# Memory attention in both layers: score and value products moved from fp32 operands to split high/low float32r operands, with new buffers, semaphores and pipeline steps

A Trainium2 kernel in raw Bass, reviewed for correctness before it was run.

## The reference

~~~python
import jax, jax.numpy as jnp
from jax import lax
import numpy as np
D_MODEL = 1024
BATCH = 1
SEQ = 512
DEPTH = 2
N_MIXERS = 2
MEM_LEN = 256
EPS = 1e-6
HG_HEADS = 8
HG_DIM = D_MODEL // HG_HEADS
HG_WIDTH = HG_HEADS * HG_DIM
HG_CHUNK = 64
GM_CHUNK = 128
GM_GROUPS = 8
GM_WIDTH = 2 * D_MODEL
GM_GROUP_DIM = GM_WIDTH // GM_GROUPS
XA_HEADS = 4
XA_DIM = D_MODEL // XA_HEADS
XA_WIDTH = XA_HEADS * XA_DIM
D_FF = 2816
N_HGRN = (DEPTH + 1) // 2
N_GMLP = DEPTH // 2
HG_IN = 4 * HG_WIDTH + XA_WIDTH
GM_IN = 2 * GM_WIDTH + XA_WIDTH
kernel_name = "hybrid_hgrn2_gmlp_memory_macaron"
def rmsnorm(x, g):
    xf = x.astype(jnp.float32)
    y = xf * lax.rsqrt(jnp.mean(xf * xf, axis=-1, keepdims=True) + EPS)
    return (y * g.astype(jnp.float32)).astype(x.dtype)
def layernorm(x, g, b):
    xf = x.astype(jnp.float32)
    mu = jnp.mean(xf, axis=-1, keepdims=True)
    xc = xf - mu
    y = xc * lax.rsqrt(jnp.mean(xc * xc, axis=-1, keepdims=True) + EPS)
    return (y * g.astype(jnp.float32) + b.astype(jnp.float32)).astype(x.dtype)
def swiglu_ffn(h, w_in, w_out):
    gate, up = jnp.split(h @ w_in, 2, axis=-1)
    return (jax.nn.silu(gate) * up) @ w_out
def memory_attention(zq, mem_k, mem_v):
    B, T, _ = zq.shape
    q = zq.reshape(B, T, XA_HEADS, XA_DIM)
    s = jnp.einsum('bthd,bmhd->bhtm', q, mem_k).astype(jnp.float32) * (XA_DIM ** -0.5)
    p = jax.nn.softmax(s, axis=-1).astype(mem_v.dtype)
    o = jnp.einsum('bhtm,bmhd->bthd', p, mem_v)
    return o.reshape(B, T, XA_WIDTH)
def hgrn2_recurrence(q, k, v, log_f):
    B, T, H, Dk = q.shape
    Dv = v.shape[-1]
    n = T // HG_CHUNK
    def to_chunks(a):
        return a.reshape(B, n, HG_CHUNK, H, a.shape[-1]).transpose(1, 0, 3, 2, 4)
    qc, kc, vc, lc = to_chunks(q), to_chunks(k), to_chunks(v), to_chunks(log_f)
    causal = jnp.tril(jnp.ones((HG_CHUNK, HG_CHUNK), dtype=bool))
    def step(S, inp):
        qn, kn, vn, ln = inp
        b = jnp.cumsum(ln, axis=2)
        b_last = b[:, :, -1:, :]
        q_dec = qn * jnp.exp(b)
        k_inv = kn * jnp.exp(-b)
        a = jnp.einsum('bhtk,bhsk->bhts', q_dec, k_inv)
        a = jnp.where(causal, a, 0.0)
        o = jnp.einsum('bhts,bhsv->bhtv', a, vn) + jnp.einsum('bhtk,bhkv->bhtv', q_dec, S)
        S_new = jnp.exp(b_last[:, :, 0, :])[..., None] * S + jnp.einsum(
            'bhsk,bhsv->bhkv', kn * jnp.exp(b_last - b), vn)
        return S_new, o
    S0 = jnp.zeros((B, H, Dk, Dv), jnp.float32)
    _, o = lax.scan(step, S0, (qc, kc, vc, lc))
    return o.transpose(1, 0, 3, 2, 4).reshape(B, T, H, Dv)
def hgrn2_mixer(zq, zf, zi, zg, lb, gnorm_g):
    B, T, _ = zq.shape
    shp = (B, T, HG_HEADS, HG_DIM)
    q = jax.nn.silu(zq.astype(jnp.float32)).reshape(shp)
    lbh = lb.astype(jnp.float32).reshape(HG_HEADS, HG_DIM)
    f = lbh + (1.0 - lbh) * jax.nn.sigmoid(zf.astype(jnp.float32).reshape(shp))
    k = 1.0 - f
    v = zi.astype(jnp.float32).reshape(shp)
    o = hgrn2_recurrence(q, k, v, jnp.log(f))
    o = rmsnorm(o, gnorm_g) * jax.nn.silu(zg.astype(jnp.float32).reshape(shp))
    return o.reshape(B, T, HG_WIDTH).astype(zq.dtype)
def chunked_spatial_gating(zu, zv, ln_g, ln_b, w_s, b_s):
    B, T, _ = zu.shape
    n = T // GM_CHUNK
    u = jax.nn.gelu(zu, approximate=False)
    v = layernorm(jax.nn.gelu(zv, approximate=False), ln_g, ln_b)
    vc = v.reshape(B, n, GM_CHUNK, GM_GROUPS, GM_GROUP_DIM)
    causal = jnp.tril(jnp.ones((GM_CHUNK, GM_CHUNK), dtype=bool))
    w = jnp.where(causal[None], w_s, 0.0).astype(v.dtype)
    mixed = jnp.einsum('gts,bnsgc->bntgc', w, vc) + b_s.T.astype(v.dtype)[None, None, :, :, None]
    return u * mixed.reshape(B, T, GM_WIDTH)
def setup_inputs(seed: int = 0) -> dict:
    key = jax.random.key(seed)
    ks = iter(jax.random.split(key, 32))
    def nrm(shape, scale):
        return jax.random.normal(next(ks), shape, jnp.float32) * scale
    def gain(shape):
        return 1.0 + nrm(shape, 0.05)
    return {
        "x": nrm((BATCH, SEQ, D_MODEL), 1.0),
        "mem": nrm((BATCH, MEM_LEN, D_MODEL), 1.0),
        "mem_norm": gain((D_MODEL,)),
        "lb_logits": nrm((DEPTH + 1, HG_WIDTH), 0.1),
        "ffn1_norm": gain((DEPTH, D_MODEL)),
        "ffn1_w_in": nrm((DEPTH, D_MODEL, 2 * D_FF), D_MODEL ** -0.5),
        "ffn1_w_out": nrm((DEPTH, D_FF, D_MODEL), D_FF ** -0.5),
        "mix_norm": gain((DEPTH, D_MODEL)),
        "mem_w_kv": nrm((DEPTH, D_MODEL, 2 * XA_WIDTH), D_MODEL ** -0.5),
        "hgrn_w_in": nrm((N_HGRN, D_MODEL, HG_IN), D_MODEL ** -0.5),
        "hgrn_gnorm": gain((N_HGRN, HG_DIM)),
        "hgrn_w_out": nrm((N_HGRN, HG_WIDTH + XA_WIDTH, D_MODEL), (HG_WIDTH + XA_WIDTH) ** -0.5),
        "gmlp_w_in": nrm((N_GMLP, D_MODEL, GM_IN), D_MODEL ** -0.5),
        "gmlp_ln_g": gain((N_GMLP, GM_WIDTH)),
        "gmlp_ln_b": nrm((N_GMLP, GM_WIDTH), 0.02),
        "gmlp_w_s": nrm((N_GMLP, GM_GROUPS, GM_CHUNK, GM_CHUNK), GM_CHUNK ** -0.5),
        "gmlp_b_s": 1.0 + nrm((N_GMLP, GM_GROUPS, GM_CHUNK), 0.1),
        "gmlp_w_out": nrm((N_GMLP, GM_WIDTH + XA_WIDTH, D_MODEL), (GM_WIDTH + XA_WIDTH) ** -0.5),
        "ffn2_norm": gain((DEPTH, D_MODEL)),
        "ffn2_w_in": nrm((DEPTH, D_MODEL, 2 * D_FF), D_MODEL ** -0.5),
        "ffn2_w_out": nrm((DEPTH, D_FF, D_MODEL), D_FF ** -0.5),
        "final_norm": gain((D_MODEL,)),
    }
def reference(x, mem, mem_norm, lb_logits, ffn1_norm, ffn1_w_in, ffn1_w_out, mix_norm, mem_w_kv,
              hgrn_w_in, hgrn_gnorm, hgrn_w_out, gmlp_w_in, gmlp_ln_g, gmlp_ln_b, gmlp_w_s, gmlp_b_s,
              gmlp_w_out, ffn2_norm, ffn2_w_in, ffn2_w_out, final_norm):
    B, T, _ = x.shape
    M = mem.shape[1]
    mem_n = rmsnorm(mem, mem_norm)
    lower_bounds = jnp.cumsum(jax.nn.softmax(lb_logits.astype(jnp.float32), axis=0), axis=0)
    for i in range(DEPTH):
        x = x + 0.5 * swiglu_ffn(rmsnorm(x, ffn1_norm[i]), ffn1_w_in[i], ffn1_w_out[i])
        h = rmsnorm(x, mix_norm[i])
        mk, mv = jnp.split(mem_n @ mem_w_kv[i], 2, axis=-1)
        mk = mk.reshape(B, M, XA_HEADS, XA_DIM)
        mv = mv.reshape(B, M, XA_HEADS, XA_DIM)
        j = i // N_MIXERS
        if i % N_MIXERS == 0:
            z = h @ hgrn_w_in[j]
            zq, zf, zi, zg, zx = jnp.split(z, [HG_WIDTH, 2 * HG_WIDTH, 3 * HG_WIDTH, 4 * HG_WIDTH], axis=-1)
            o_mix = hgrn2_mixer(zq, zf, zi, zg, lower_bounds[i], hgrn_gnorm[j])
            w_out = hgrn_w_out[j]
        else:
            z = h @ gmlp_w_in[j]
            zu, zv, zx = jnp.split(z, [GM_WIDTH, 2 * GM_WIDTH], axis=-1)
            o_mix = chunked_spatial_gating(zu, zv, gmlp_ln_g[j], gmlp_ln_b[j], gmlp_w_s[j], gmlp_b_s[j])
            w_out = gmlp_w_out[j]
        o_mem = memory_attention(zx, mk, mv)
        x = x + jnp.concatenate([o_mix, o_mem], axis=-1) @ w_out
        x = x + 0.5 * swiglu_ffn(rmsnorm(x, ffn2_norm[i]), ffn2_w_in[i], ffn2_w_out[i])
    return rmsnorm(x, final_norm)
_drawn_inputs = setup_inputs
def setup_inputs(seed=0):
    import zlib
    import numpy as np
    out = dict(_drawn_inputs(seed))
    spreads = {}
    factors = {'mem_norm': 8.0,
     'lb_logits': 49.357,
     'gmlp_ln_g': 18.53,
     'gmlp_ln_b': 46.871,
     'hgrn_gnorm': 5.54,
     'gmlp_b_s': 6.622,
     'ffn2_norm': 6.035}
    for name, (base, spread) in spreads.items():
        noise = np.random.default_rng([zlib.crc32(name.encode()), seed]).standard_normal(out[name].shape)
        drawn = base * np.exp(spread * noise) if base else spread * noise
        out[name] = __import__('jax').numpy.asarray(drawn.astype(out[name].dtype))
    for name, factor in factors.items():
        out[name] = (out[name] * factor).astype(out[name].dtype)
    return out
~~~

## The kernel before

This version passed the check below.

Parts that the change does not touch are left out, as marked.

~~~python
from contextlib import ExitStack
import numpy as np
import concourse.bass as bass
from concourse import mybir
from concourse.alu_op_type import AluOpType as ALU
F32 = mybir.dt.float32
F32R = mybir.dt.float32r
I32 = mybir.dt.int32
ACT = mybir.ActivationFunctionType
AX_X = mybir.AxisListType.X
P = 128
EPS = 1e-6
D = 1024
DB = D // P
T = 512
MEM = 256
MB = MEM // P
FF = 2816
FB = FF // P
HEADS = 8
CHUNK = 64
NCH = T // CHUNK
TB = T // P
GW = 2048
GB = GW // P
GROUPS = 8
XH = 4
XSCALE = 256 ** -0.5
KU = 8
KV_SHIFT = 16
LANES = 4
VECTORS = (("mem_norm", DB), ("ffn1_norm", 2 * DB), ("mix_norm", 2 * DB), ("ffn2_norm", 2 * DB),
           ("lb_logits", 3 * DB), ("hgrn_gnorm", 1), ("gmlp_ln_g", GB), ("gmlp_ln_b", GB))
ROWS = {}
# ... lines 35 to 38 left out
NROWS = _at
assert NROWS <= P
class Phase:
    quad = 0
    group = 0
    def __init__(self, units, groups):
        self.q0, self.g0 = Phase.quad, Phase.group
        self.units, self.groups = units, groups
# ... lines 47 to 51 left out
def hybrid_trunk(nc, a, out):
# ... lines 53 to 59 left out
    LAST = len(phases) - 1
    HALF = LANES * P
    FINAL_LANES = 2 * (FB // 2)
# ... lines 63 to 69 left out
    OUT_ROWS = {"ffn_out": [(0, 0, 8), (8, 8, 8), (16, 16, FB - 16)],
                "hgrn_out": [(8, 16, 8), (0, 0, 8)],
                "gmlp_out": [(16, 16, 8), (0, 0, 8), (8, 8, 8)]}
    GAINS = [ROWS["ffn1_norm"], ROWS["mix_norm"], ROWS["ffn2_norm"],
             ROWS["ffn1_norm"] + DB, ROWS["mix_norm"] + DB, ROWS["ffn2_norm"] + DB]
    k_scratch = nc.dram_tensor("k_scratch", (16, P, MEM), F32).ap()
    v_scratch = nc.dram_tensor("v_scratch", (16, P, MEM), F32).ap()
    KV_QUADS = ("k", "k", "v", "v", "k", "k", "v", "v")
    def kv_turn_of(it):
        return KV_QUADS[:it].count(KV_QUADS[it])
    with ExitStack() as ctx:
        def sb(name, shape, dt=F32):
            return ctx.enter_context(nc.sbuf_tensor(name, shape, dt))
        sems = {}
        def sem(name):
            if name not in sems:
                sems[name] = ctx.enter_context(nc.semaphore(name))
# ... lines 87 to 92 left out
        with nc.sbuf_tensor("raw", [P, LANES * KU * P + P], F32) as raw:
# ... lines 94 to 100 left out
        with nc.sbuf_tensor("sq_parts", [P, 2, T], F32R) as sq_parts:
# ... lines 102 to 106 left out
        with nc.sbuf_tensor("h_hi", [P, DB, T], F32R) as h_hi, nc.sbuf_tensor("h_lo", [P, DB, T], F32R) as h_lo:
# ... lines 108 to 110 left out
        with nc.sbuf_tensor("act_hi", [P, 24, T], F32R) as act_hi, nc.sbuf_tensor("act_lo", [P, 24, T], F32R) as act_lo:
            pass
        work = sb("work", [P, 48, T])
        ones_r = sb("ones_r", [P, P], F32R)
        vecs = sb("vecs", [P, NROWS])
        acc = [ctx.enter_context(nc.psum_tensor(f"acc{i}", [P, T], F32)) for i in range(LANES)]
        mix = [ctx.enter_context(nc.psum_tensor(f"mix{i}", [P, T], F32)) for i in range(4)]
        sq_sum, sq_one = sq[:, 0, :], sq[:, 1, :]
        mem_hi = act_hi[:, 0:4, :].rearrange("p b (k m) -> p (b k) m", k=2)
        mem_lo = act_lo[:, 0:4, :].rearrange("p b (k m) -> p (b k) m", k=2)
        mem_raw = work[:, 40:44, :].rearrange("p b t -> p (b t)").rearrange("p (mb c) -> p mb c", mb=MB)
        mem_junk = work[:, 36:38, :].rearrange("p b t -> p (b t)")
        x_raw = work[:, 16:24, :].rearrange("p b t -> p (b t)").rearrange("p (tb c) -> p tb c", tb=TB)
        vec_rows = work[:, 38, 0:P]
        def f32(ap):
            return ap.bitcast(F32)
        def loop(eng, lo, hi, body):
            if hi - lo == 1:
                body(lo)
            else:
                with eng.Fori(lo, hi) as it:
                    body(it)
        def stand_alone(eng):
            eng.sem_inc(sem("wait_passed"), 1)
        def ahead(q, j):
            return (q, j + 2) if j + 2 < LANES else (q + 1, j - 2)
        def blocks_ahead(kind, r, g):
# ... lines 138 to 149 left out
        class Final:
            def __init__(self, phase):
                self.ph = phase
                self.gain = bs_all[:].rearrange("p g t -> p (g t)")
                self.part, self.whole, self.rstd = small[:, 44:48], small[:, 68:72], small[:, 72:76]
            def at(self, lane):
                return self.ph.q0 + lane // LANES, lane % LANES
            def rows(self, tb, half):
# ... lines 158 to 170 left out
            def tensor(self, pe, n_ffn):
                for lane in range(FINAL_LANES):
# ... lines 173 to 181 left out
                    for tb in range(TB):
                        bank, toks = (acc, mix)[half][tb][:], slice(tb * P, (tb + 1) * P)
                        if half == 0 and i == 0:
                            pe.wait_ge(acc_read, self.ph.g0 - LANES + tb + 1)
                        for kk in range(2):
                            k = 2 * i + kk
# ... lines 188 to 211 left out
            def first_gained(self, dve, tb):
                dve.wait_ge(sem("rows_squared"), TB)
                if tb == 0:
                    dve.wait_ge(sem("final_gain_loaded"), 16)
                    dve.tensor_scalar(self.part, self.part, 1.0 / D, EPS, ALU.mult, ALU.add).then_inc(sem("part_ready"), 1)
                dve.tensor_tensor(self.rows(tb, 0), self.rows(tb, 0), self.gain[:, 0:HALF], ALU.mult).then_inc(
                    sem("first_gained"), 1)
            def root(self, act, tb):
                act.wait_ge(sem("rows_squared"), TB + tb + 1)
                act.activation(self.rstd[:, tb:tb + 1], self.whole[:, tb:tb + 1], ACT.Sqrt, scale=1.0 / D,
                               bias=self.part[:, tb:tb + 1]).then_inc(sem("final_std"), 1)
            def second_scaled(self, dve, tb):
                r = self.rstd[:, tb:tb + 1]
# ... lines 225 to 229 left out
            def first_scaled(self, act, tb):
                act.wait_ge(sem("final_rstd"), tb + 1)
                act.activation(self.rows(tb, 0), self.rows(tb, 0), ACT.Copy,
                               scale=self.rstd[:, tb:tb + 1]).then_inc(sem("rows_by_scalar"), 1)
            def vector(self, dve, lo):
                for lane in range(FINAL_LANES):
# ... lines 236 to 248 left out
            def scalar(self, act, hi):
                act.preload_act_table(ACT.Sqrt)
                for lane in range(FINAL_LANES):
                    if 1 <= lane <= DB:
                        act.wait_ge(sem("x_back"), lane)
                        act.activation(out_rows[:, :, (lane - 1) * P:lane * P],
                                       mix[(lane - 1) % 2][:].rearrange("p (tb c) -> p tb c", tb=TB),
                                       ACT.Copy).then_inc(sem("x_by_token"), 1)
                    behind = lane - FB // 2
                    if behind in (1, 2):
# ... lines 259 to 271 left out
                pool.wait_ge(sem("mixed_ready"), GB)
                pool.dma_start(self.gain, a["final_norm"].rearrange("(o c) -> o c", o=1).to_broadcast([P, D])).then_inc(
                    sem("final_gain_loaded"), 16)
            def store(self, sp):
                out_v = out[0].rearrange("(tb p) c -> p tb c", p=P)
                for tb in range(TB):
                    for half, done in ((0, "rows_by_scalar"), (1, "rows_by_vector")):
                        sp.wait_ge(sem(done), tb + 1)
                        sp.dma_start(out_v[:, tb, HALF * half:HALF * (half + 1)], self.rows(tb, half)).then_inc(
                            sem("stored"), 16)
                sp.wait_ge(sem("stored"), 16 * 2 * TB)
        class Attention:
            def __init__(self, layer, phase, kv_at, tmp_at):
                self.layer, self.ph = layer, phase
                self.kT = work[:, kv_at:kv_at + 4, :].rearrange("p b (k m) -> p (b k) m", k=2)
                self.v = work[:, kv_at + 4:kv_at + 8, :].rearrange("p h (mb c) -> p h mb c", mb=MB)
                self.qT = work[:, tmp_at:tmp_at + 4, :]
                self.p = work[:, tmp_at + 4:tmp_at + 6, :].rearrange("p b (k m) -> p (b k) m", k=2)
                self.pT = work[:, tmp_at + 6:tmp_at + 8, :]
            def load(self, pool):
                pool.wait_ge(unit_done, LANES * self.ph.q0)
                for j in range(LANES):
                    pool.wait_ge(sem(f"k_stored{j}"), 16 * 4)
                    pool.wait_ge(sem(f"mv_stored{j}"), 16 * 4)
                b = DB * self.layer
                pool.dma_start(self.kT, k_scratch[b:b + DB].rearrange("b p m -> p b m")).then_inc(sem("kv_loaded"), 16)
                pool.dma_start(self.v.rearrange("p h mb c -> p (h mb) c"),
                               v_scratch[b:b + DB].rearrange("b p c -> p b c")).then_inc(sem("kv_loaded"), 16)
            def tensor(self, pe, s):
                if s % 2 == 0 and 0 <= (s - 4) // 2 < XH and s >= 4:
                    h = (s - 4) // 2
                    n = XH * self.layer + h
                    pe.wait_ge(sem("pT_ready"), 2 * (n + 1))
                    for dv in range(2):
                        for mb in range(MB):
                            m = pe.matmul(mix[2 + dv][:], self.v[:, h, mb, dv * P:(dv + 1) * P], self.pT[:, mb, :],
                                          start=(mb == 0), stop=(mb == MB - 1))
                    m.then_inc(sem("pv_done"), 1)
                if s % 2 == 0 and s >= 2 and (s - 2) // 2 < XH:
                    h = (s - 2) // 2
                    n = XH * self.layer + h
                    if h == 0:
                        pe.wait_ge(sem("kv_loaded"), 32 * (self.layer + 1))
                    pe.wait_ge(acc_read, self.ph.g0 + 2 * h + 2)
                    if n:
                        pe.wait_ge(sem("exp_done"), TB * n)
                    for tb in range(TB):
                        for d in range(2):
                            m = pe.matmul(mix[tb // 2][:, (tb % 2) * MEM:(tb % 2 + 1) * MEM],
                                          self.qT[:, 2 * (h % 2) + d, tb * P:(tb + 1) * P],
                                          self.kT[:, 2 * h + d, :], start=(d == 0), stop=(d == 1))
                    m.then_inc(sem("scores_done"), 1)
                if s % 2 == 1 and s >= 3 and (s - 3) // 2 < XH:
                    h = (s - 3) // 2
                    n = XH * self.layer + h
                    pe.wait_ge(sem("p_ready"), TB * (n + 1))
                    if n:
                        pe.wait_ge(sem("o_mem_lo"), 2 * n)
                    for mb in range(MB):
                        for tb in range(TB):
                            m = pe.transpose(mix[2 + mb][:, tb * P:(tb + 1) * P],
                                             self.p[:, tb, mb * P:(mb + 1) * P], ident[:])
                    m.then_inc(sem("p_turned"), 1)
            def vector(self, dve, s):
                if 1 <= s <= 2 * XH:
                    u = s - 1
                    dve.wait_ge(unit_done, LANES * self.ph.q0 + u + 1)
                    if u >= 4:
                        dve.wait_ge(sem("scores_done"), XH * self.layer + u // 2 - 1)
                    dve.tensor_tensor(self.qT[:, u % 4, :], acc[u % LANES][:], rstd[:], ALU.mult).then_inc(acc_read, 1)
                if s % 2 == 1 and s >= 3 and (s - 3) // 2 < XH:
                    n = XH * self.layer + (s - 3) // 2
                    mx, neg, tot, inv = small[:, 0:4], small[:, 4:8], small[:, 8:12], small[:, 12:16]
                    dve.wait_ge(sem("scores_done"), n + 1)
                    for b in range(2):
                        dve.tensor_reduce(mx[:, 2 * b:2 * b + 2], mix[b][:].rearrange("p (k m) -> p k m", k=2), AX_X,
                                          ALU.max).then_inc(sem("max_done"), 1)
                    dve.wait_ge(sem("max_done"), 2 * (n + 1))
                    dve.tensor_scalar(neg, mx, -XSCALE, None, ALU.mult).then_inc(sem("neg_max_ready"), 1)
                if s % 2 == 1 and s >= 5 and (s - 5) // 2 < XH:
                    h = (s - 5) // 2
                    n = XH * self.layer + h
                    for dv in range(2):
                        b = 16 + 2 * h + dv
                        dve.wait_ge(sem("o_mem_hi"), 2 * n + dv + 1)
                        dve.tensor_tensor(act_lo[:, b, :], mix[2 + dv][:], f32(act_hi[:, b, :]),
                                          ALU.subtract).then_inc(sem("o_mem_lo"), 1)
                if s % 2 == 1 and s >= 3 and (s - 3) // 2 < XH:
                    n = XH * self.layer + (s - 3) // 2
                    dve.wait_ge(sem("exp_done"), TB * (n + 1))
                    dve.reciprocal(inv, tot).then_inc(sem("inv_ready"), 1)
                    dve.wait_ge(sem("inv_ready"), n + 1)
                    for tb in range(TB):
                        dve.tensor_scalar(self.p[:, tb, :], self.p[:, tb, :], inv[:, tb:tb + 1], None,
                                          ALU.mult).then_inc(sem("p_ready"), 1)
            def scalar(self, act, s):
                if s % 2 == 1 and s >= 5 and (s - 5) // 2 < XH:
                    h = (s - 5) // 2
                    n = XH * self.layer + h
                    act.wait_ge(sem("pv_done"), n + 1)
                    for dv in range(2):
                        act.activation(act_hi[:, 16 + 2 * h + dv, :], mix[2 + dv][:],
                                       ACT.Copy).then_inc(sem("o_mem_hi"), 1)
                if s % 2 == 1 and s >= 3 and (s - 3) // 2 < XH:
                    h = (s - 3) // 2
                    n = XH * self.layer + h
                    act.wait_ge(sem("neg_max_ready"), n + 1)
                    if n:
                        act.wait_ge(sem("p_turned"), n)
                    for tb in range(TB):
                        act.activation(self.p[:, tb, :], mix[tb // 2][:, (tb % 2) * MEM:(tb % 2 + 1) * MEM], ACT.Exp,
                                       bias=small[:, 4 + tb:5 + tb], scale=XSCALE,
                                       accum_out=small[:, 8 + tb:9 + tb]).then_inc(sem("exp_done"), 1)
                if s % 2 == 0 and s >= 4 and (s - 4) // 2 < XH:
                    h = (s - 4) // 2
                    n = XH * self.layer + h
                    act.wait_ge(sem("p_turned"), n + 1)
                    if n:
                        act.wait_ge(sem("pv_done"), n)
                    for mb in range(MB):
                        act.activation(self.pT[:, mb, :], mix[2 + mb][:], ACT.Copy).then_inc(sem("pT_ready"), 1)
        class Hgrn:
            def __init__(self, phase):
                self.ph = phase
                (self.q, self.k, self.b, self.eb, self.enb, self.qdec, self.kinv,
                 self.khat) = (work[:, 8 + i, :] for i in range(8))
                self.vT, self.sg, self.khat_t, self.v_t, self.a_m = (work[:, 32 + i, :] for i in range(5))
                self.state = work[:, 37:39, :].rearrange("p b t -> p (b t)")
                self.sq_hi, self.sq_lo = sq_parts[:, 0, :], sq_parts[:, 1, :]
                self.mask = pair[:, 0, :].bitcast(I32)
                self.restart = pair[:, 1, :]
                self.decay = small[:, 16:16 + NCH]
                self.lb = small[:, 24:32]
                self.one_less_lb = small[:, 32:40]
            def tensor(self, pe, h, j, finish):
                n = h - 1
                pairs = [slice(P * i, P * (i + 1)) for i in range(TB)]
                if j == 0:
                    if finish:
                        pe.wait_ge(sem("state_done"), (NCH - 1) * n)
                    else:
                        pe.wait_ge(sem("o_mem_lo"), 2 * XH)
                    pe.wait_ge(acc_read, self.ph.g0 + 2 * XH + LANES * h - 1)
                    for c in pairs:
                        m = pe.transpose(mix[3][:, c], self.vT[:, c], ident[:])
# ... lines 417 to 455 left out
            def vector(self, dve, h, j, own, mixer, finish):
                n = h - 1
                if j == 0:
                    if mixer:
                        dve.wait_ge(sem("khat_ready"), n + 1)
                        dve.wait_ge(unit_done, self.unit_of(h, 0))
                        dve.tensor_tensor(tmp[:, 2, :], acc[3][:], rstd[:], ALU.mult).then_inc(acc_read, 1)
                    if finish:
                        dve.wait_ge(sem("o_rstd"), n)
                        dve.scalar_tensor_tensor(tmp[:, 5, :], mix[1][:], vecs[:, ROWS["hgrn_gnorm"]:ROWS["hgrn_gnorm"] + 1],
                                                 tmp[:, 5, :], ALU.mult, ALU.mult).then_inc(sem("o_scaled"), 1)
                    if own:
                        if mixer:
                            dve.wait_ge(sem("q_ready"), n + 1)
                        dve.wait_ge(unit_done, self.unit_of(h, 1))
                        dve.tensor_tensor(tmp[:, 0, :], acc[0][:], rstd[:], ALU.mult).then_inc(acc_read, 1)
                    if mixer:
                        dve.wait_ge(sem("g_den"), n + 1)
# ... lines 474 to 477 left out
                    if finish:
                        dve.wait_ge(sem("o_hi"), n)
                        dve.tensor_tensor(act_lo[:, h - 2, :], tmp[:, 4, :], f32(act_hi[:, h - 2, :]),
                                          ALU.subtract).then_inc(sem("o_lo"), 1)
                if j == 2:
                    if own:
                        dve.wait_ge(unit_done, self.unit_of(h, 2))
                        if mixer:
                            dve.wait_ge(sem("g_ready"), n + 1)
                        dve.tensor_tensor(tmp[:, 2, :], acc[1][:], rstd[:], ALU.mult).then_inc(acc_read, 1)
                    if mixer:
                        dve.wait_ge(sem("kv_done"), n + 1)
# ... lines 490 to 505 left out
                if j == 3 and mixer:
                    dve.wait_ge(sem("o_sq_hi"), n + 1)
                    dve.tensor_tensor(self.sq_lo, tmp[:, 4, :], f32(self.sq_hi), ALU.subtract).then_inc(sem("o_sq_lo"), 1)
                if j == 3 and own:
                    dve.wait_ge(unit_done, self.unit_of(h, 3))
# ... lines 511 to 604 left out
        class Gmlp:
# ... lines 606 to 643 left out
            def tok_turn(self, pe, s):
                pe.wait_ge(rstd_ready, s + 1)
                pe.wait_ge(sem("exp_done"), TB * 2 * XH)
                for n in range(TB):
                    m = pe.transpose(mix[0][:, P * n:P * (n + 1)], rstd[:, P * n:P * (n + 1)], ident[:])
# ... lines 649 to 653 left out
            def v_tensor(self, pe, vq, j):
# ... lines 655 to 658 left out
                for n in range(TB):
                    toks = slice(P * n, P * (n + 1))
                    if j == 0:
                        if vq == 0:
                            pe.wait_ge(acc_read, self.ph.g0 + LANES + n + 1)
                        else:
                            pe.wait_ge(sem("v_gelu"), TB * (vq - 1) + n + 1)
# ... lines 666 to 698 left out
            def u_vector(self, dve, it, j):
                c = LANES * it + j
                dve.wait_ge(unit_done, LANES * (self.ph.q0 + 6) + c + 1)
                if type(it) is not int or c >= 2:
                    dve.wait_ge(sem("u_ready"), c - 1)
                dve.tensor_tensor(tmp[:, j % 2, :], acc[j][:], rstd[:], ALU.mult).then_inc(acc_read, 1)
            def u_scalar(self, act, it, j):
                c = LANES * it + j
                act.wait_ge(acc_read, self.ph.g0 + 2 * XH + c + 1)
                act.activation(work[:, 24 + c, :], tmp[:, j % 2, :], ACT.Gelu).then_inc(sem("u_ready"), 1)
            def norm_vector(self, dve, bt, j):
                m = LANES * bt + j
# ... lines 711 to 743 left out
            def rest_vector(self, dve, bt, j):
                m, t = LANES * bt + j, tmp[:, 4 + j % 2, :]
                dve.wait_ge(sem("mix_hi"), m + 1)
                dve.tensor_tensor(act_lo[:, m, :], t, f32(act_hi[:, m, :]), ALU.subtract).then_inc(sem("mix_lo"), 1)
            def mix_pool(self, pool, bt, j):
                m = LANES * bt + j
                pool.wait_ge(sem("mixed_ready"), m + 1)
                pool.wait_ge(sem("u_ready"), m + 1)
                t = tmp[:, 4 + j % 2, :]
                pool.tensor_tensor(t, t, work[:, 24 + m, :], ALU.mult).then_inc(sem("mix_prod"), 1)
            def mix_scalar(self, act, bt, j):
                m = LANES * bt + j
                act.wait_ge(sem("mix_prod"), m + 1)
                act.activation(act_hi[:, m, :], tmp[:, 4 + j % 2, :], ACT.Copy).then_inc(sem("mix_hi"), 1)
        v_stats_sb = sb("v_stats_sb", [P, TB, 4, 6])
        in_phases = [i for i, (kind, _) in enumerate(phases) if kind.endswith("_in")]
        mixes = {}
        for i, (kind, ph) in enumerate(phases):
            if kind == "hgrn_in":
                mixes[i] = (Attention(0, ph, 0, 24), Hgrn(ph))
            if kind == "gmlp_in":
                mixes[i] = (Attention(1, ph, 24, 32), Gmlp(ph))
        final = Final(phases[LAST][1])
        block = ctx.enter_context(nc.Block())
        @block.sync
        def _(sp):
            for mb in range(MB):
                sp.dma_start(mem_raw[:, mb, :], a["mem"][0, mb * P:(mb + 1) * P, :]).then_inc(sem(f"mem_loaded{mb}"), 16)
            def load(q, j, src, nkb=KU, fresh=False):
                if not fresh:
                    sp.wait_ge(unit_done, LANES * q + j - 3)
                    stand_alone(sp)
                sp.dma_start(lane_of(raw, q, j)[:, 0:nkb, :], src).then_inc(w_loaded[j], 16)
            def cols(block):
                return bass.ds(block * P, P)
            for it, kind in enumerate(KV_QUADS):
# ... lines 780 to 837 left out
        def _(pe):
# ... lines 839 to 850 left out
            pe.wait_ge(sem("gain_loaded"), 16)
            pe.transpose(acc[2][:, 0:DB], vec_rows[0:DB, :], ident[0:DB, 0:DB]).then_inc(sem("vecs_turned"), 1)
            keep_busy(8)
            def turn_vectors():
                pe.wait_ge(sem("mem_rstd_wide"), MB)
                for mb in range(MB):
                    pe.matmul(acc[3][:, mb * P:(mb + 1) * P], tmp[:, 5, mb * P:(mb + 1) * P], ident[:], start=True,
# ... lines 858 to 861 left out
            def turn_x(u):
# ... lines 863 to 868 left out
                m.then_inc(sem("x_turned"), 1)
            def unit(q, j, operands, bank, start, stop, each=None):
                pe.wait_ge(w_lo_ready, LANES * q + j + 1)
                last = len(operands) - 1
# ... lines 873 to 1017 left out
        def _(dve):
# ... lines 1019 to 1044 left out
            dve.tensor_copy(rstd[:, 0:MEM], acc[3][:, 0:MEM]).then_inc(sem("mem_rstd_ready"), 1)
            dve.tensor_copy(vecs[:], acc[3][:, MEM:MEM + NROWS]).then_inc(sem("vecs_ready"), 1)
            dve.wait_ge(sem("mem_rstd_ready"), 1)
            def take_x(u):
                dve.wait_ge(sem("x_turned"), u + 1)
                dve.tensor_copy(x[:, u, :], mix[2 + u % 2][:]).then_inc(sem("x_ready"), 1)
            def lower_bounds():
# ... lines 1052 to 1057 left out
                for i in range(3):
                    dve.tensor_tensor(e[i], lg[i], top, ALU.subtract).then_inc(sem("lb_shifted"), 1)
                dve.wait_ge(sem("lb_exp"), 1)
                dve.tensor_tensor(top, e[0], e[1], ALU.add).then_inc(sem("lb_step"), 1)
# ... lines 1062 to 1073 left out
            def h_rest(s, m_, t):
                dve.wait_ge(h_hi_ready, DB * s + m_ + 1)
                dve.tensor_tensor(h_lo[:, m_, :], t, f32(h_hi[:, m_, :]), ALU.subtract).then_inc(h_lo_ready, 1)
            def kv_quad(it):
                first, turn = it == 0, kv_turn_of(it)
                def take(j):
                    if KV_QUADS[it] == "k":
                        dve.wait_ge(unit_done, LANES * it + j + 1)
                        if turn:
                            dve.wait_ge(sem(f"k_stored{j}"), 16 * turn)
                        dve.tensor_tensor(tmp[:, j, 0:MEM], acc[j][:, 0:MEM], rstd[:, 0:MEM], ALU.mult).then_inc(acc_read, 1)
                    if 2 <= LANES * it + j < DB + 2:
                        take_x(LANES * it + j - 2)
# ... lines 1087 to 1111 left out
            def norm_stats(s):
                dve.wait_ge(ss_done, s + 1)
                dve.tensor_scalar(rstd[:], mix[3][:], 1.0 / D, EPS, ALU.mult, ALU.add).then_inc(var_ready, 1)
                dve.wait_ge(std_ready, s + 1)
                dve.reciprocal(rstd[:], rstd[:]).then_inc(rstd_ready, 1)
                dve.wait_ge(rstd_ready, s + 1)
            s = n_ffn = 0
            for i, (kind, ph) in enumerate(phases):
                if kind == "ffn_in":
# ... lines 1121 to 1124 left out
                    def body(it, first=False):
                        f0 = FB * n_ffn + 2 * it
                        def gate(j):
                            dve.wait_ge(unit_done, LANES * (ph.q0 + it) + j + 1)
                            dve.tensor_tensor(tmp[:, j, :], acc[j][:], rstd[:], ALU.mult).then_inc(acc_read, 1)
                        def up(j):
                            gate(j)
                            dve.wait_ge(acc_read, ph.g0 + LANES * it + j + 1)
                            dve.wait_ge(silu_done, f0 + j // 2 + 1)
                            dve.tensor_tensor(tmp[:, j, :], tmp[:, j, :], tmp[:, j - 1, :], ALU.mult).then_inc(prod_done, 1)
                        def rest(j):
                            f = 2 * it + j // 2
                            dve.wait_ge(act_hi_ready, f0 + j // 2 + 1)
                            dve.tensor_tensor(act_lo[:, f, :], tmp[:, j, :], f32(act_hi[:, f, :]),
                                              ALU.subtract).then_inc(act_lo_ready, 1)
                        lo(ph.q0 + it, 2)
                        if first:
# ... lines 1142 to 1150 left out
                        rest(3)
                    body(0, first=True)
                    loop(dve, 1, FB // 2, body)
                elif kind == "hgrn_in":
                    att, hg = mixes[i]
                    for u in range(12):
                        if u == 1:
                            norm_stats(s)
                        att.vector(dve, u)
                        if u >= 8:
                            hg.vector(dve, 0, u - 8, True, False, False)
                        lo(*ahead(ph.q0 + u // LANES, u % LANES))
                    def body(h, finish=True):
                        for j in range(LANES):
                            hg.vector(dve, h, j, True, True, finish)
                            lo(*ahead(ph.q0 + 2 + h, j))
                    body(1, finish=False)
                    loop(dve, 2, HEADS, body)
                elif kind == "gmlp_in":
                    att, gm = mixes[i]
                    for u in range(12):
                        if u == 1:
                            norm_stats(s)
                        if u == 11:
                            gm.tok_take(dve)
                        gm.setup_vector(dve, u)
                        att.vector(dve, u)
                        lo(*ahead(ph.q0 + u // LANES, u % LANES))
                    def v_body(it):
                        for j in range(LANES):
                            gm.v_stats(dve, it, j)
                            lo(*ahead(ph.q0 + 2 + it, j))
                    loop(dve, 1, 4, v_body)
                    for j in range(LANES):
                        if j:
                            gm.u_vector(dve, 0, j - 1)
                        gm.v_stats(dve, 4, j)
                        lo(*ahead(ph.q0 + 6, j))
                    gm.v_stats_end(dve)
                    gm.u_vector(dve, 0, 3)
                    def u_body(it, first=False):
# ... lines 1192 to 1208 left out
                else:
# ... lines 1210 to 1213 left out
                    def body(it, beside=None):
                        def take(g):
                            m_, t = LANES * it + g, tmp[:, 4 + g % 2, :]
                            dve.wait_ge(unit_done, LANES * (ph.q0 + nr * it + nr - 1) + g + 1)
                            dve.scalar_tensor_tensor(x[:, m_, :], acc[g][:], scale, x[:, m_, :], ALU.mult,
                                                     ALU.add).then_inc(acc_read, 1)
                            dve.wait_ge(acc_read, ph.g0 + m_ + 1)
                            gained(s, m_, t)
                            h_rest(s, m_, t)
# ... lines 1223 to 1257 left out
        def _(act):
            act.dma_start(vec_rows[0:DB, :], a["mem_norm"].rearrange("(r c) -> r c", c=P)).then_inc(sem("gain_loaded"), 16)
            act.preload_act_table(ACT.Sqrt)
            def hi(q, j, nkb=KU):
                act.wait_ge(w_loaded[j], 16 * (q + 1))
                act.activation(lane_of(w_hi, q, j)[:, 0:nkb], lane_of(raw, q, j)[:, 0:nkb], ACT.Copy).then_inc(w_hi_ready, 1)
            hi(0, 0)
            act.wait_ge(sem("vecs_ready"), 1)
# ... lines 1266 to 1280 left out
            def h_top(s, m_, t):
                act.wait_ge(xg_ready, DB * s + m_ + 1)
                act.activation(h_hi[:, m_, :], t, ACT.Copy).then_inc(h_hi_ready, 1)
            def take_v(it, p):
                turn = kv_turn_of(it)
                act.wait_ge(unit_done, LANES * it + 2 * p + 2)
                for mb in range(MB):
                    at = 2 * p + mb
                    if turn:
                        act.wait_ge(sem(f"mv_stored{at}"), 16 * turn)
                    act.activation(tmp[:, at, MEM:2 * MEM], acc[at][:, 0:MEM], ACT.Copy,
                                   scale=small[:, 60 + mb:61 + mb]).then_inc(sem("v_staged"), 1)
# ... lines 1293 to 1312 left out
            def root(s):
                act.wait_ge(var_ready, s + 1)
                act.activation(rstd[:], rstd[:], ACT.Sqrt).then_inc(std_ready, 1)
            s = n_ffn = 0
            for i, (kind, ph) in enumerate(phases):
                if kind == "ffn_in":
                    def body(it, first=False):
                        f0 = FB * n_ffn + 2 * it
                        def silu(j):
                            act.wait_ge(acc_read, ph.g0 + LANES * it + j + 1)
                            act.activation(tmp[:, j, :], tmp[:, j, :], ACT.Silu).then_inc(silu_done, 1)
                        def top(j):
                            act.wait_ge(prod_done, f0 + j // 2 + 1)
                            act.activation(act_hi[:, 2 * it + j // 2, :], tmp[:, j, :], ACT.Copy).then_inc(act_hi_ready, 1)
                        hi(ph.q0 + it, 2)
                        if first:
# ... lines 1329 to 1336 left out
                    body(0, first=True)
                    loop(act, 1, FB // 2, body)
                elif kind == "hgrn_in":
                    att, hg = mixes[i]
                    for u in range(12):
                        if u == 1:
                            root(s)
                            act.preload_act_table_set("natural_log_exp_and_others")
                        att.scalar(act, u)
                        if u >= 8:
                            hg.scalar(act, 0, u - 8, True, False, False)
                        hi(*ahead(ph.q0 + u // LANES, u % LANES))
                    def body(h, finish=True):
                        for j in range(LANES):
                            hg.scalar(act, h, j, True, True, finish)
                            hi(*ahead(ph.q0 + 2 + h, j))
                    body(1, finish=False)
                    loop(act, 2, HEADS, body)
                elif kind == "gmlp_in":
                    att, gm = mixes[i]
                    for u in range(12):
                        if u == 1:
                            root(s)
                        att.scalar(act, u)
                        hi(*ahead(ph.q0 + u // LANES, u % LANES))
                        if u == 11:
                            for n in range(TB - 1):
                                gm.v_scalar(act, 0, n)
                    for vq in range(1, 4):
                        for j in range(LANES):
                            if j == 0:
                                gm.v_scalar(act, vq - 1, TB - 1)
                            hi(*ahead(ph.q0 + 2 + vq, j))
                        for n in range(TB - 1):
                            gm.v_scalar(act, vq, n)
                    for j in range(LANES):
                        if j == 0:
                            gm.v_scalar(act, 3, TB - 1)
# ... lines 1375 to 1432 left out
        def _(pool):
# ... lines 1434 to 1441 left out
            for name, n in VECTORS[1:]:
                v = a[name]
                flat = v if len(v.shape) == 1 else v.rearrange("l c -> (l c)")
                pool.dma_start(vec_rows[at:at + n, :], flat.rearrange("(r c) -> r c", c=P)).then_inc(sem("rows_loaded"), 16)
                at += n
            mask, restart = pair[:, 0, :].bitcast(I32), pair[:, 1, :]
# ... lines 1448 to 1466 left out
            def store_k(it, j):
                n = LANES * kv_turn_of(it) + j
                pool.wait_ge(acc_read, n + 1)
                stand_alone(pool)
                pool.dma_start(k_scratch[n], tmp[:, j, 0:MEM]).then_inc(sem(f"k_stored{j}"), 16)
            def store_v(it, j):
                n = LANES * kv_turn_of(it) + j
                pool.wait_ge(sem("v_staged"), n + 1)
                stand_alone(pool)
                pool.dma_start(v_scratch[n], tmp[:, j, MEM:2 * MEM]).then_inc(sem(f"mv_stored{j}"), 16)
            for it, kind in enumerate(KV_QUADS):
                for j in range(LANES):
# ... lines 1479 to 1521 left out
_INS = ["x", "mem", "mem_norm", "lb_logits", "ffn1_norm", "ffn1_w_in", "ffn1_w_out", "mix_norm", "mem_w_kv",
        "hgrn_w_in", "hgrn_gnorm", "hgrn_w_out", "gmlp_w_in", "gmlp_ln_g", "gmlp_ln_b", "gmlp_w_s", "gmlp_b_s",
        "gmlp_w_out", "ffn2_norm", "ffn2_w_in", "ffn2_w_out", "final_norm"]
_OUTS = [((1, T, D), "float32")]
def kernel(**inputs):
# ... lines 1527 to 1530 left out
    for name in _INS:
        arr = np.ascontiguousarray(inputs[name])
        arrays[f"in_{name}_dram"] = arr
        args[name] = nc.dram_tensor(f"in_{name}_dram", arr.shape, mybir.dt.from_np(arr.dtype),
                                    kind="ExternalInput").ap()
    outs = []
    for i, (shape, dtype) in enumerate(_OUTS):
        dt = mybir.dt.from_np(np.dtype(dtype))
        outs.append(nc.dram_tensor(f"out_{i}_dram", shape, dt, kind="ExternalOutput").ap())
# ... lines 1540 to 1543 left out
~~~

## The change

The change replaces the fp32 matmuls of memory attention (q·k and p·v) with three float32r matmuls each: high·high, high·low and low·high. ScalarE writes the rounded high half of q, k, v and transposed p, and VectorE subtracts it from the original to give the low half. The low halves of k and v overwrite the loaded data in place, while their high halves are kept for two heads at a time. The remaining halves go into blocks of `work` that are idle during attention, seen through the float32r tensors `act_hi` and `act_lo`.

~~~diff
--- before.py
+++ after.py
@@ -121,8 +121,10 @@
         mem_raw = work[:, 40:44, :].rearrange("p b t -> p (b t)").rearrange("p (mb c) -> p mb c", mb=MB)
         mem_junk = work[:, 36:38, :].rearrange("p b t -> p (b t)")
         x_raw = work[:, 16:24, :].rearrange("p b t -> p (b t)").rearrange("p (tb c) -> p tb c", tb=TB)
         vec_rows = work[:, 38, 0:P]
+        def halves_at(b, n):
+            return act_hi[:, b:b + n, :] if b < 24 else act_lo[:, b - 24:b - 24 + n, :]
         def f32(ap):
             return ap.bitcast(F32)
         def loop(eng, lo, hi, body):
             if hi - lo == 1:
@@ -280,47 +282,87 @@
                         sp.dma_start(out_v[:, tb, HALF * half:HALF * (half + 1)], self.rows(tb, half)).then_inc(
                             sem("stored"), 16)
                 sp.wait_ge(sem("stored"), 16 * 2 * TB)
         class Attention:
-            def __init__(self, layer, phase, kv_at, tmp_at):
+            def __init__(self, layer, phase, kv_at, kv_hi_at, q_hi_at, q_lo_at, p_at, pT_hi_at, pT_lo_at):
                 self.layer, self.ph = layer, phase
-                self.kT = work[:, kv_at:kv_at + 4, :].rearrange("p b (k m) -> p (b k) m", k=2)
-                self.v = work[:, kv_at + 4:kv_at + 8, :].rearrange("p h (mb c) -> p h mb c", mb=MB)
-                self.qT = work[:, tmp_at:tmp_at + 4, :]
-                self.p = work[:, tmp_at + 4:tmp_at + 6, :].rearrange("p b (k m) -> p (b k) m", k=2)
-                self.pT = work[:, tmp_at + 6:tmp_at + 8, :]
+                self.k_raw, self.v_raw = work[:, kv_at:kv_at + 4, :], work[:, kv_at + 4:kv_at + 8, :]
+                self.k_lo, self.v_lo = halves_at(kv_at, 4), halves_at(kv_at + 4, 4)
+                self.k_hi, self.v_hi = halves_at(kv_hi_at, 2), halves_at(kv_hi_at + 2, 2)
+                self.q_hi, self.q_lo = halves_at(q_hi_at, 4), halves_at(q_lo_at, 4)
+                self.p = work[:, p_at:p_at + 2, :].rearrange("p b (k m) -> p (b k) m", k=2)
+                self.pT_hi, self.pT_lo = halves_at(pT_hi_at, 2), halves_at(pT_lo_at, 2)
             def load(self, pool):
                 pool.wait_ge(unit_done, LANES * self.ph.q0)
                 for j in range(LANES):
                     pool.wait_ge(sem(f"k_stored{j}"), 16 * 4)
                     pool.wait_ge(sem(f"mv_stored{j}"), 16 * 4)
                 b = DB * self.layer
-                pool.dma_start(self.kT, k_scratch[b:b + DB].rearrange("b p m -> p b m")).then_inc(sem("kv_loaded"), 16)
-                pool.dma_start(self.v.rearrange("p h mb c -> p (h mb) c"),
-                               v_scratch[b:b + DB].rearrange("b p c -> p b c")).then_inc(sem("kv_loaded"), 16)
+                pool.dma_start(self.k_raw.rearrange("p b (k m) -> p (b k) m", k=2),
+                               k_scratch[b:b + DB].rearrange("b p m -> p b m")).then_inc(sem("k_loaded"), 16)
+                pool.dma_start(self.v_raw.rearrange("p h (mb c) -> p (h mb) c", mb=MB),
+                               v_scratch[b:b + DB].rearrange("b p c -> p b c")).then_inc(sem("v_loaded"), 16)
+            def split_of(self, s):
+                if s in (2, 3, 5, 7):
+                    yield "k", (s - 1) // 2
+                if s % 2 == 1 and 3 <= s <= 9:
+                    yield "v", (s - 3) // 2
+            def split_top(self, act, s):
+                for what, h in self.split_of(s):
+                    n = XH * self.layer + h
+                    if what == "k":
+                        act.wait_ge(sem("k_loaded"), 16 * (self.layer + 1))
+                        if h >= 2:
+                            act.wait_ge(sem("scores_done"), n - 1)
+                        act.activation(self.k_hi[:, h % 2, :], self.k_raw[:, h, :], ACT.Copy).then_inc(sem("k_hi"), 1)
+                    else:
+                        act.wait_ge(sem("v_loaded"), 16 * (self.layer + 1))
+                        if h >= 2:
+                            act.wait_ge(sem("pv_done"), n - 1)
+                        act.activation(self.v_hi[:, h % 2, :], self.v_raw[:, h, :], ACT.Copy).then_inc(sem("v_hi"), 1)
+            def split_rest(self, dve, s):
+                for what, h in self.split_of(s):
+                    n = XH * self.layer + h
+                    if what == "k":
+                        dve.wait_ge(sem("k_hi"), n + 1)
+                        dve.tensor_tensor(self.k_lo[:, h, :], self.k_raw[:, h, :], f32(self.k_hi[:, h % 2, :]),
+                                          ALU.subtract).then_inc(sem("k_lo"), 1)
+                    else:
+                        dve.wait_ge(sem("v_hi"), n + 1)
+                        dve.tensor_tensor(self.v_lo[:, h, :], self.v_raw[:, h, :], f32(self.v_hi[:, h % 2, :]),
+                                          ALU.subtract).then_inc(sem("v_lo"), 1)
             def tensor(self, pe, s):
                 if s % 2 == 0 and 0 <= (s - 4) // 2 < XH and s >= 4:
                     h = (s - 4) // 2
                     n = XH * self.layer + h
-                    pe.wait_ge(sem("pT_ready"), 2 * (n + 1))
+                    pe.wait_ge(sem("pT_lo"), 2 * (n + 1))
+                    pe.wait_ge(sem("v_lo"), n + 1)
+                    v_hi, v_lo = [part.rearrange("p (mb c) -> p mb c", mb=MB)
+                                  for part in (self.v_hi[:, h % 2, :], self.v_lo[:, h, :])]
                     for dv in range(2):
+                        cols = slice(dv * P, (dv + 1) * P)
                         for mb in range(MB):
-                            m = pe.matmul(mix[2 + dv][:], self.v[:, h, mb, dv * P:(dv + 1) * P], self.pT[:, mb, :],
-                                          start=(mb == 0), stop=(mb == MB - 1))
+                            pe.matmul(mix[2 + dv][:], v_hi[:, mb, cols], self.pT_hi[:, mb, :], start=(mb == 0), stop=False)
+                            pe.matmul(mix[2 + dv][:], v_hi[:, mb, cols], self.pT_lo[:, mb, :], start=False, stop=False)
+                            m = pe.matmul(mix[2 + dv][:], v_lo[:, mb, cols], self.pT_hi[:, mb, :], start=False,
+                                          stop=(mb == MB - 1))
                     m.then_inc(sem("pv_done"), 1)
                 if s % 2 == 0 and s >= 2 and (s - 2) // 2 < XH:
                     h = (s - 2) // 2
                     n = XH * self.layer + h
-                    if h == 0:
-                        pe.wait_ge(sem("kv_loaded"), 32 * (self.layer + 1))
-                    pe.wait_ge(acc_read, self.ph.g0 + 2 * h + 2)
+                    pe.wait_ge(sem("k_lo"), n + 1)
+                    pe.wait_ge(sem("q_lo"), 2 * (n + 1))
                     if n:
                         pe.wait_ge(sem("exp_done"), TB * n)
+                    k_hi, k_lo = [part.rearrange("p (d m) -> p d m", d=2)
+                                  for part in (self.k_hi[:, h % 2, :], self.k_lo[:, h, :])]
                     for tb in range(TB):
+                        bank, toks = mix[tb // 2][:, (tb % 2) * MEM:(tb % 2 + 1) * MEM], slice(tb * P, (tb + 1) * P)
                         for d in range(2):
-                            m = pe.matmul(mix[tb // 2][:, (tb % 2) * MEM:(tb % 2 + 1) * MEM],
-                                          self.qT[:, 2 * (h % 2) + d, tb * P:(tb + 1) * P],
-                                          self.kT[:, 2 * h + d, :], start=(d == 0), stop=(d == 1))
+                            at = 2 * (h % 2) + d
+                            pe.matmul(bank, self.q_hi[:, at, toks], k_hi[:, d, :], start=(d == 0), stop=False)
+                            pe.matmul(bank, self.q_hi[:, at, toks], k_lo[:, d, :], start=False, stop=False)
+                            m = pe.matmul(bank, self.q_lo[:, at, toks], k_hi[:, d, :], start=False, stop=(d == 1))
                     m.then_inc(sem("scores_done"), 1)
                 if s % 2 == 1 and s >= 3 and (s - 3) // 2 < XH:
                     h = (s - 3) // 2
                     n = XH * self.layer + h
@@ -334,12 +376,20 @@
                     m.then_inc(sem("p_turned"), 1)
             def vector(self, dve, s):
                 if 1 <= s <= 2 * XH:
                     u = s - 1
+                    n = 2 * XH * self.layer + u
                     dve.wait_ge(unit_done, LANES * self.ph.q0 + u + 1)
-                    if u >= 4:
-                        dve.wait_ge(sem("scores_done"), XH * self.layer + u // 2 - 1)
-                    dve.tensor_tensor(self.qT[:, u % 4, :], acc[u % LANES][:], rstd[:], ALU.mult).then_inc(acc_read, 1)
+                    dve.tensor_tensor(tmp[:, 4 + u % 2, :], acc[u % LANES][:], rstd[:], ALU.mult).then_inc(acc_read, 1)
+                    dve.wait_ge(sem("q_hi"), n + 1)
+                    dve.tensor_tensor(self.q_lo[:, u % 4, :], tmp[:, 4 + u % 2, :], f32(self.q_hi[:, u % 4, :]),
+                                      ALU.subtract).then_inc(sem("q_lo"), 1)
+                if s % 2 == 0 and s >= 4 and (s - 4) // 2 < XH:
+                    n = XH * self.layer + (s - 4) // 2
+                    for mb in range(MB):
+                        dve.wait_ge(sem("pT_hi"), 2 * n + mb + 1)
+                        dve.tensor_tensor(self.pT_lo[:, mb, :], mix[2 + mb][:], f32(self.pT_hi[:, mb, :]),
+                                          ALU.subtract).then_inc(sem("pT_lo"), 1)
                 if s % 2 == 1 and s >= 3 and (s - 3) // 2 < XH:
                     n = XH * self.layer + (s - 3) // 2
                     mx, neg, tot, inv = small[:, 0:4], small[:, 4:8], small[:, 8:12], small[:, 12:16]
                     dve.wait_ge(sem("scores_done"), n + 1)
@@ -364,8 +414,14 @@
                     for tb in range(TB):
                         dve.tensor_scalar(self.p[:, tb, :], self.p[:, tb, :], inv[:, tb:tb + 1], None,
                                           ALU.mult).then_inc(sem("p_ready"), 1)
             def scalar(self, act, s):
+                if 1 <= s <= 2 * XH:
+                    u = s - 1
+                    act.wait_ge(acc_read, self.ph.g0 + u + 1)
+                    if u >= 4:
+                        act.wait_ge(sem("scores_done"), XH * self.layer + u // 2 - 1)
+                    act.activation(self.q_hi[:, u % 4, :], tmp[:, 4 + u % 2, :], ACT.Copy).then_inc(sem("q_hi"), 1)
                 if s % 2 == 1 and s >= 5 and (s - 5) // 2 < XH:
                     h = (s - 5) // 2
                     n = XH * self.layer + h
                     act.wait_ge(sem("pv_done"), n + 1)
@@ -388,9 +444,9 @@
                     act.wait_ge(sem("p_turned"), n + 1)
                     if n:
                         act.wait_ge(sem("pv_done"), n)
                     for mb in range(MB):
-                        act.activation(self.pT[:, mb, :], mix[2 + mb][:], ACT.Copy).then_inc(sem("pT_ready"), 1)
+                        act.activation(self.pT_hi[:, mb, :], mix[2 + mb][:], ACT.Copy).then_inc(sem("pT_hi"), 1)
         class Hgrn:
             def __init__(self, phase):
                 self.ph = phase
                 (self.q, self.k, self.b, self.eb, self.enb, self.qdec, self.kinv,
@@ -759,11 +815,11 @@
         in_phases = [i for i, (kind, _) in enumerate(phases) if kind.endswith("_in")]
         mixes = {}
         for i, (kind, ph) in enumerate(phases):
             if kind == "hgrn_in":
-                mixes[i] = (Attention(0, ph, 0, 24), Hgrn(ph))
+                mixes[i] = (Attention(0, ph, 0, 12, 24, 8, 28, 30, 34), Hgrn(ph))
             if kind == "gmlp_in":
-                mixes[i] = (Attention(1, ph, 24, 32), Gmlp(ph))
+                mixes[i] = (Attention(1, ph, 24, 6, 32, 0, 36, 38, 4), Gmlp(ph))
         final = Final(phases[LAST][1])
         block = ctx.enter_context(nc.Block())
         @block.sync
         def _(sp):
@@ -1159,8 +1215,9 @@
                         att.vector(dve, u)
                         if u >= 8:
                             hg.vector(dve, 0, u - 8, True, False, False)
                         lo(*ahead(ph.q0 + u // LANES, u % LANES))
+                        att.split_rest(dve, u)
                     def body(h, finish=True):
                         for j in range(LANES):
                             hg.vector(dve, h, j, True, True, finish)
                             lo(*ahead(ph.q0 + 2 + h, j))
@@ -1175,8 +1232,9 @@
                             gm.tok_take(dve)
                         gm.setup_vector(dve, u)
                         att.vector(dve, u)
                         lo(*ahead(ph.q0 + u // LANES, u % LANES))
+                        att.split_rest(dve, u)
                     def v_body(it):
                         for j in range(LANES):
                             gm.v_stats(dve, it, j)
                             lo(*ahead(ph.q0 + 2 + it, j))
@@ -1345,8 +1403,9 @@
                         att.scalar(act, u)
                         if u >= 8:
                             hg.scalar(act, 0, u - 8, True, False, False)
                         hi(*ahead(ph.q0 + u // LANES, u % LANES))
+                        att.split_top(act, u)
                     def body(h, finish=True):
                         for j in range(LANES):
                             hg.scalar(act, h, j, True, True, finish)
                             hi(*ahead(ph.q0 + 2 + h, j))
@@ -1358,8 +1417,9 @@
                         if u == 1:
                             root(s)
                         att.scalar(act, u)
                         hi(*ahead(ph.q0 + u // LANES, u % LANES))
+                        att.split_top(act, u)
                         if u == 11:
                             for n in range(TB - 1):
                                 gm.v_scalar(act, 0, n)
                     for vq in range(1, 4):
~~~

## The check

The check is the build for the chip, then a run in the instruction-level simulator with its race detector on. The run must end, and the outputs must be finite and agree with the reference within bounds. The ways it can end:

A. it passes
B. a data race: two accesses to the same memory (SBUF, PSUM or DRAM) that nothing orders, a PSUM bank conflict among them
C. a semaphore race: a wait that different increments can meet, or an increment or clear that is not ordered with a wait and can change what the wait sees
D. deadlock or hang: instructions wait on each other for ever, whether the build finds the cycle, the simulator stops, or the run times out
E. NaN or inf turns up in an output or on the way
F. wrong values: finite, but they differ from the reference by more than the check allows
G. a read of memory that was never written or still holds another tile's data, or an access out of bounds
H. the build refuses the kernel: no space, an operand or instruction that the hardware rules do not allow, or a check of the builder such as low-precision accumulation
I. the chip stops the program with an error

## The review, before the run

**Placement.** Existing code treats `act_lo[:, m]` and `work[:, 24 + m]` as the same bytes, and `halves_at` follows that.
- Layer 0 uses 0–7 for k/v, 8–11 for q_lo, 12–15 for k_hi/v_hi, 24–27 for q_hi, 28–29 for p, 30–31 for pT_hi and 34–35 for pT_lo.
- Layer 1 uses 24–31, 0–3, 6–9, 32–35, 36–37, 38–39 and 4–5 in the same order.
- Neither set overlaps itself or the o_mem blocks 16–23 and 40–47. Earlier ffn_out reads end before the first write, through `unit_done` or `k_loaded`.

**Least trusted place: Hgrn blocks 8–15 while head 0 starts at u = 8.**
- Blocks 8 and 9 are q_lo for head 2. DVE waited `scores_done` ≥ 3 at s = 7, and ACT waited `neg_max_ready` ≥ 3, so they are free.
- Blocks 10, 11 and 13 are read by head 3's scores and are free from s = 9.
- Block 14 is free after `pv_done` ≥ 3 at s = 9. Block 15 is free only at s = 11, where ACT passes `pv_done` ≥ 4 and DVE passes `o_mem_hi` ≥ 8 before `hg` with j = 3.
- The visible DVE writes for h = 0 at j = 0 and j = 2 go to `tmp` 0 and 2. The b, exp and khat results need zf, which is first taken at j = 2, so they should fall in j = 3. Part of this code is not shown.
- In layer 1, `v_scalar` at u = 11 follows ACT's `pv_done` ≥ 8, so reuse of 0–9 is ordered. `setup_vector` is not shown, and a scratch use of `tmp` 4/5 or of 0–9 there would conflict.

**Single and double buffers.**
- `tmp[:, 4 + u % 2]`: DVE writes it, ACT reads it after `acc_read` g0+u+1, and DVE reads it after `q_hi`. The write for u+2 follows both reads. The last ffn_out reader is DVE's own `h_rest`.
- `q_hi` slot u%4: u = 4, 5 wait `scores_done` ≥ 1 and u = 6, 7 wait ≥ 2, which are heads 0 and 1. `q_lo` inherits this order through `q_hi`.
- `k_hi[h % 2]`: heads 2 and 3 wait `scores_done` ≥ n−1, so head h−2 is finished, including DVE's subtraction. `v_hi` does the same with `pv_done`.
- `pT_hi` waits `pv_done` ≥ n, and `pT_lo` follows `pT_hi`.
- In-place `k_lo`/`v_lo`: DVE waits for ACT's read through `k_hi`/`v_hi` ≥ n+1, and ACT waited for the DMA.

**Counts.** In layer 1, h = 0, PE waits `q_lo` ≥ 10 (8+2), `k_lo` ≥ 5, `pT_lo` ≥ 10 and `v_lo` ≥ 5, all reachable. `k_loaded` and `v_loaded` reach 16 and then 32.

**Deadlock.**
- k halves appear at s = 2, 3, 5, 7 for scores at s = 2, 4, 6, 8. v halves appear at s = 3, 5, 7, 9 for PV at s = 4, 6, 8, 10.
- The tightest case is head 0's k. PE at s = 2 waits for `split_rest(2)`, which comes after `lo` of unit 4. That unit's load needs only unit 0 done, so there is no cycle.
- At even s, DVE waits `pT_hi`, which needs PE's transposes at s−1. Those need only DVE's s−1 work.
- `lo` at each step already waited for ACT's `hi` at the same step, so `split_rest` adds no new direction of waiting.

**PSUM.** DVE reads `mix[2+mb]` only after ACT's `pT_hi` for that bank. ACT may then be on the other bank. PV overwrites both banks only after `pT_lo` ≥ 2(n+1). Each score group runs its six matmuls to the end before the next group starts in the same bank. That order fits the Trainium skill's PSUM page, where a group's start clears the written-bits of the bank but not its data.

**Shapes and types.** `k_raw[:, h]` holds d = 0, 1 × 256, and `v_raw[:, h]` holds mb × 256, matching the later rearranges. All matmul operands are float32r written by ACT or DVE, the pattern the weights and o_mem already use. `pT_lo` has one PSUM input.

**Numerics.** Only low·low is dropped, the usual loss for this split, and p is normalised before it is split.

Chances: A 77%, B 8%, C 2%, D 4%, E 1%, F 4%, G 1%, H 2%, I 1%.

Forecast: A

## The result

The version passed the check. It also gave the right result on a Trainium2 chip.

## Why

The pass and the right result on the chip cover all the code, including the lines left out. The lines shown explain the riskiest places as follows.

**Reused blocks of `work`.** In layer 0, `q_lo` is blocks 8–11, `k_hi` is 12–13 and `v_hi` is 14–15. These are also `Hgrn`'s eight blocks `work[:, 8 + i, :]`, and head 0 starts at u = 8 while attention is still running.
- Blocks 8 and 9 are read last by head 2's scores. At s = 7, DVE's `dve.wait_ge(sem("scores_done"), n + 1)` is a wait for 3, and ACT's `neg_max_ready` wait follows from it.
- Blocks 10, 11 and 13 are read last by head 3's scores. At s = 9 the same wait asks for 4.
- Block 15 is read last by head 3's PV. At s = 11 ACT runs `act.wait_ge(sem("pv_done"), n + 1)` with n = 3, before `hg.scalar` in that step.

A first write to block 15 at u = 10 would have had no such wait before it (not run).

**`pT_lo` at blocks 34–35.** These are `khat_t` and `v_t`. PE's first head transposes wait for `pe.wait_ge(sem("o_mem_lo"), 2 * XH)`, which is 8. That count is reached only after head 3's PV, the last reader of `pT_lo`. The writers of `khat_t` and `v_t` are left out, but a copy of those transposes must come after them.

**The PSUM banks of transposed p.** Two engines now read `mix[2 + mb]`. DVE waits for `pT_hi` at `2 * n + mb + 1`, so ACT has finished that bank. PE waits for `pT_lo` at `2 * (n + 1)` before PV starts in the same banks. Had PE kept its old kind of wait, on ACT's copy alone, PV could have written a bank while DVE read it (not run).

**Two-deep buffers.** `k_hi[:, h % 2]` is refilled for head 2 only after `scores_done` ≥ n − 1 = 1, which is head 0's scores. `v_hi` does the same with `pv_done`. PE's scores need `k_lo`, so a finished score also shows that DVE has read `k_hi`. For head 2 in layer 0 these waits are a second guard: `att.scalar`, which runs before `split_top`, has already waited for `scores_done` ≥ 1 in its q step at s = 5, and for `pv_done` ≥ 2 at s = 7.

**In-place low halves.** `k_lo` lies on `k_raw`. ACT reads `k_raw` first, and DVE then waits for `k_hi` ≥ n + 1 before it overwrites the block. Each subtraction reads and writes the same elements.

**Counts across layers.** For layer 1, head 0, n = 4. PE then waits for `q_lo` ≥ 10, `k_lo` ≥ 5, `pT_lo` ≥ 10 and `v_lo` ≥ 5. Layer 0 supplies 8, 4, 8 and 4, and the first steps of layer 1 supply the rest.

**No cycle at head 0.** In DVE's order at s = 2, `lo` of the unit two ahead comes before `split_rest`. PE's scores at s = 2 wait for that `split_rest`. The `lo` in front of it needs weights whose load waits for `unit_done` up to the phase's first unit, because of `LANES * q + j - 3`. PE has already run that unit, since `q_lo` is built from it.

**Accumulation.** Each score group runs its six matmuls before the next `start` in that bank. With `d` outside `tb`, the second group's start would clear the first group's written-bits in the middle of its sum (not run).

**Numerics.** Three products are kept and only low·low is dropped. The check accepted the result.

The evidence gives no error size and no timing. It also does not show line by line why `setup_vector`, `v_scalar` and the rest of `Hgrn` keep clear of the new buffers.

## On a chip

The Trainium skill's PSUM page says that the chip does not arbitrate two engines on one bank and quadrant, so a missing wait could show there as an error or as wrong data. Here the version was also run on a Trainium2 chip and gave the right result. That rests on the reported run, which gives no error margin and no number of repeats.

## The review in hindsight

The forecast was right. The step that decided it was the walk through "Hgrn blocks 8–15 while head 0 starts at u = 8". It matched each block it listed with its last PE reader and with a wait already made at s = 7, 9 or 11. The PSUM step, with PV held back by `pT_lo` ≥ 2(n+1), closed a second risk.

There are two gaps. The review lists "34–35 for pT_lo" but compares layer 0's placement with itself, the o_mem blocks and the earlier ffn_out reads, then checks Hgrn only over 8–15. `khat_t` and `v_t` are `work[:, 32 + i, :]` for i = 2 and 3, which are the same two blocks. The wait that orders them, `pe.wait_ge(sem("o_mem_lo"), 2 * XH)`, was printed and could have been quoted. Block 12 is also missing from the list; head 2's scores are its last reader, so the wait at s = 7 covers it.

## What to carry to other kernels

When scratch data moves into blocks that another phase owns, list every view of each block, find its last reader, and name the wait that the next writer passes after that read. When a second engine starts reading the same bank and quadrant of PSUM, order the two reads against each other, since the chip does not arbitrate them, and make the next matmul into that bank and quadrant wait for both. When one product becomes several accumulating matmuls, finish each group before the next start in the same bank, since the Trainium skill's PSUM page says a start clears the written-bits of the whole bank in the quadrants it writes.
